# A change to a kernel

A Trainium2 kernel in Tile. Each change is traced through the code before it is run; then its result is given, and at the end why.

## The inputs

From the reference program:

~~~python
D_MODEL = 1024
BATCH = 1
SEQ = 512
DEPTH = 1
HEAD_DIM = 64
RWKV_HEADS = 12
RWKV_WIDTH = RWKV_HEADS * HEAD_DIM
DECAY_LORA = 64
ICLR_LORA = 64
GATE_LORA = 128
ATTN_GROUPS = ((128, 1), (512, 4), (2048, 16))
HEADS_PER_GROUP = 4
ATTN_HEADS = HEADS_PER_GROUP * len(ATTN_GROUPS)
ATTN_WIDTH = ATTN_HEADS * HEAD_DIM
ATTN_OUT_WIDTH = HEADS_PER_GROUP * HEAD_DIM
ATTN_BLOCK = 128
ROPE_THETA = 10000.0
D_FF = -(-8 * D_MODEL // (3 * 256)) * 256
SHIFT_WIDTH = 3 * RWKV_WIDTH + DECAY_LORA + ICLR_LORA + GATE_LORA
IN_WIDTH = SHIFT_WIDTH + 3 * ATTN_WIDTH + 2 * D_MODEL
NORM_EPS = 1e-6
GN_EPS = 64e-5
kernel_name = "hybrid_rwkv7_dilated_attn_gated_block"
_drawn_inputs = setup_inputs
def setup_inputs(seed: int = 0) -> dict:
    key = jax.random.key(seed)
    ks = iter(jax.random.split(key, 32))
    f32 = jnp.float32
    nrm = lambda shape, sc: jax.random.normal(next(ks), shape, f32) * sc
    L, D, RW = DEPTH, D_MODEL, RWKV_WIDTH
    return {
        "x": nrm((BATCH, SEQ, D), 1.0),
        "c": nrm((BATCH, D), 1.0),
        "w_ada": nrm((L, D, 6 * D), 0.5 * D ** -0.5),
        "b_ada": nrm((L, 6 * D), 0.02),
        "g_pre_mix": 1.0 + nrm((L, D), 0.05),
        "g_post_mix": 1.0 + nrm((L, D), 0.05),
        "w_in": nrm((L, D, IN_WIDTH), D ** -0.5),
        "mu_shift": jax.random.uniform(next(ks), (L, SHIFT_WIDTH), f32, 0.0, 1.0),
        "w0": jax.random.uniform(next(ks), (L, RW), f32, -5.0, -0.5),
        "w2": nrm((L, DECAY_LORA, RW), 0.1 * DECAY_LORA ** -0.5),
        "a0": nrm((L, RW), 0.5),
        "a2": nrm((L, ICLR_LORA, RW), 0.5 * ICLR_LORA ** -0.5),
        "g2": nrm((L, GATE_LORA, RW), GATE_LORA ** -0.5),
        "k_k": 0.85 + nrm((L, RW), 0.05),
        "k_a": 1.0 + nrm((L, RW), 0.05),
        "r_k": nrm((L, RWKV_HEADS, HEAD_DIM), 0.1),
        "lnx_w": 1.0 + nrm((L, RW), 0.05),
        "lnx_b": nrm((L, RW), 0.02),
        "w_a": nrm((L, RW, D), RW ** -0.5),
        "w_b": nrm((L, ATTN_OUT_WIDTH, D), ATTN_OUT_WIDTH ** -0.5),
        "w_out": nrm((L, D, D), D ** -0.5),
        "g_pre_ffn": 1.0 + nrm((L, D), 0.05),
        "g_post_ffn": 1.0 + nrm((L, D), 0.05),
        "w_ffn_in": nrm((L, D, 2 * D_FF), D ** -0.5),
        "w_ffn_out": nrm((L, D_FF, D), D_FF ** -0.5),
    }
def setup_inputs(seed=0):
    import zlib
    import numpy as np
    out = dict(_drawn_inputs(seed))
    spreads = {}
    factors = {'g_post_mix': 3.384,
     'w2': 8.0,
     'k_k': 3.272,
     'k_a': 2.807,
     'lnx_w': 4.983,
     'lnx_b': 8.0,
     'g_pre_ffn': 2.806,
     'g_post_ffn': 4.11}
    for name, (base, spread) in spreads.items():
        noise = np.random.default_rng([zlib.crc32(name.encode()), seed]).standard_normal(out[name].shape)
        drawn = base * np.exp(spread * noise) if base else spread * noise
        out[name] = __import__('jax').numpy.asarray(drawn.astype(out[name].dtype))
    for name, factor in factors.items():
        out[name] = (out[name] * factor).astype(out[name].dtype)
    return out
~~~

## The kernel

This version passes the check below. Parts that the changes do not touch are left out, as marked.

~~~python
import math
from contextlib import ExitStack
import numpy as np
import concourse.bass as bass
import concourse.tile as tile
from concourse import mybir
from concourse._compat import with_exitstack
F32 = mybir.dt.float32
F32R = mybir.dt.float32r
AF = mybir.ActivationFunctionType
ALU = mybir.AluOpType
AX = mybir.AxisListType
PSUM = bass.MemoryType.PSUM
DRAM = bass.MemoryType.DRAM
P = 128
D = 1024
S = 512
KT = D // P
NTT = S // P
HD = 64
NPAIR = 6
GP = 3
NCH = 8
C = 64
DFF = 2816
NF = DFF // P
KAPPA = math.exp(-0.5)
NEG = -1.0e30
EPS = 1e-6
GN_EPS = 64e-5
V_MU = 0
V_W0, V_A0, V_KK, V_KA, V_RK, V_LW, V_LB = (20 + 6 * i for i in range(7))
V_BADA = 62
V_GM = 110
V_GF = 118
V_PM = 126
V_PF = 134
NV = 142
C_ID = 0
C_BO = 128
C_MS = 256
C_MI = 320
NC1 = 384
A_COS = 0
A_SIN = 512
# ... lines 46 to 49 left out
W_RK = 0
W_ATT = 14
W_GATE = 32
W_AB = 48
W_OUT = 56
W_FI = 64
W_FO = W_FI + 2 * NF
NW = W_FO + NF
@with_exitstack
def block_kernel(ctx, tc, x, vec, cst, cst2, cst3, crow, ada, win0, lora, wts, out):
    nc = tc.nc
    V, A, G = nc.vector, nc.scalar, nc.gpsimd
    const = ctx.enter_context(tc.tile_pool(name="const", bufs=1))
    wp = ctx.enter_context(tc.tile_pool(name="wp", bufs=2))
    pp = ctx.enter_context(tc.tile_pool(name="pp", bufs=1, space=PSUM))
    NB = {"mm": 3, "b": 2, "c": 2, "y": 1}
    dp = ctx.enter_context(tc.tile_pool(name="dp", bufs=1, space=DRAM))
    cnt = [0]
    def nm(s):
        cnt[0] += 1
        return f"{s}_{cnt[0]}"
    def bank(tag="b"):
        return pp.tile([P, 512], F32, tag=tag, name=nm("ps"), bufs=NB[tag])
    def r32(ap):
        return ap.bitcast(F32)
    def mm(o, l, r, start, stop):
        return nc.tensor.matmul(o, l, r, start=start, stop=stop)
    def split(hi, lo, src):
        A.copy(hi, src)
        V.tensor_tensor(out=lo, in0=src, in1=r32(hi), op=ALU.subtract)
    def weights(i, pool=None):
        with tc.high_priority():
            raw = wp.tile([P, 1024], F32, tag="raw", name=nm("raw"), bufs=3)
            nc.sync.dma_start(raw, wts[i])
            if pool is None:
                hi = wp.tile([P, 1024], F32R, tag="hi", name=nm("hi"))
                lo = wp.tile([P, 1024], F32R, tag="lo", name=nm("lo"))
            else:
                hi = pool.tile([P, 1024], F32R, tag="hx", name=nm("hx"), bufs=6)
                lo = pool.tile([P, 1024], F32R, tag="lx", name=nm("lx"), bufs=6)
            split(hi, lo, raw)
        return hi, lo
    def mm3(o, wh, wl, ah, al, start, stop):
        mm(o, wh, ah, start, False)
        mm(o, wh, al, False, False)
        mm(o, wl, ah, False, stop)
    vc = const.tile([P, NV], F32, name="vc")
    cs1 = const.tile([P, NC1], F32, name="cs1")
    small = const.tile([P, 64], F32, name="small")
    ident = cs1[:, C_ID:C_ID + P]
# ... lines 100 to 102 left out
    scanmask = const.tile([P, 520], mybir.dt.bfloat16, name="scanmask")
# ... lines 104 to 109 left out
    omu = const.tile([P, 20], F32, name="omu")
    oka = const.tile([P, 6], F32, name="oka")
    silur = const.tile([P, D], F32, name="silur")
    modv = const.tile([P, 48], F32, name="modv")
    nc.scalar.dma_start(silur, crow.to_broadcast([P, D]))
    A.activation(silur, silur, AF.Silu)
    def vcol(base, i):
        return vc[:, base + i:base + i + 1]
    def rstd_of(pool, ss, n, width, eps):
        t = pool.tile([P, width], F32, tag="rstd", name=nm("rstd"), bufs=2)
        A.activation(t, ss, AF.Sqrt, scale=1.0 / n, bias=eps)
        V.reciprocal(t, t)
        return t
    def ada_col(pool, tag, bufs, i, eng):
        aw = pool.tile([P, D], F32, tag=tag, name=nm("aw"), bufs=bufs)
        eng.dma_start(aw, ada[i])
        V.scalar_tensor_tensor(out=aw, in0=aw, scalar=1.0, in1=silur, op0=ALU.mult, op1=ALU.mult, accum_out=modv[:, i:i + 1])
    def ada_comb(q, gbase, comb, banks):
        cols = slice(8 * q, 8 * q + 8)
        V.tensor_tensor(out=modv[:, cols], in0=modv[:, cols], in1=vc[:, V_BADA + 8 * q:V_BADA + 8 * q + 8], op=ALU.add)
        V.tensor_tensor(out=modv[:, cols], in0=modv[:, cols], in1=vc[:, gbase:gbase + 8], op=ALU.mult)
        for h in range(2):
            ps = bank(banks)
            for j in range(4):
                i = 8 * q + 4 * h + j
                mm(ps[:, j * P:(j + 1) * P], modv[:, i:i + 1].to_broadcast([P, P]), ident, True, True)
            A.copy(comb[:, h * 512:(h + 1) * 512], ps)
    d_gate = [dp.tile([P, S], F32, name=f"d_gate{i}") for i in range(16)]
    d_z = [dp.tile([P, S], F32, name=f"d_z{i}") for i in range(6)]
    d_o = [dp.tile([P, S], F32, name=f"d_o{i}") for i in range(2)]
    d_q, d_k, d_v = ([[dp.tile([P, S], F32, name=f"d_{n}{g}{i}") for i in range(2)] for g in range(3)] for n in "qkv")
    phA = ExitStack()
    hp_ = phA.enter_context(tc.tile_pool(name="hp", bufs=1))
    hh = hp_.tile([P, KT, S], F32R, name="hh")
    hl = hp_.tile([P, KT, S], F32R, name="hl")
    cs2 = hp_.tile([P, NC2], F32, name="cs2")
    tp = phA.enter_context(tc.tile_pool(name="tp", bufs=10))
    phR = ExitStack()
    lp = phR.enter_context(tc.tile_pool(name="lp", bufs=1))
    lw_h = lp.tile([P, S], F32R, name="lw_h")
    lw_l = lp.tile([P, S], F32R, name="lw_l")
    lg_h = lp.tile([P, S], F32R, name="lg_h")
    lg_l = lp.tile([P, S], F32R, name="lg_l")
    def tmp(tag="t", bufs=None):
        return tp.tile([P, 520], F32, tag=tag, name=nm("t"), bufs=bufs)
    def shift_evac(ps, ci, dst):
        t = tmp()[:, 0:S]
        A.activation(t, ps, AF.Copy, scale=omu[:, ci:ci + 1])
        V.tensor_copy(dst[:, 0:1], t[:, 0:1])
        V.scalar_tensor_tensor(out=dst[:, 1:S], in0=ps[:, 0:S - 1], scalar=vcol(V_MU, ci), in1=t[:, 1:S], op0=ALU.mult, op1=ALU.add)
    def gemm_in(i):
        wh, wl = weights(i)
        ps = bank("mm")
        for k in range(KT):
            w = slice(k * P, (k + 1) * P)
            mm3(ps, wh[:, w], wl[:, w], hh[:, k, :], hl[:, k, :], k == 0, k == KT - 1)
        return ps
    def perm_view(t):
        return t.rearrange("p (r l) -> p l r", r=4)
    def nat_view(t):
        return t.rearrange("p (l r) -> p l r", r=4)
    def spill_qk(ps, g, hp, dst):
        sh = tmp("tg", 3)[:, 0:S]
        V.stream_shuffle(sh, ps, [i ^ 16 for i in range(32)])
        t1 = tmp("tg", 3)[:, 0:S]
        V.tensor_tensor(out=t1, in0=ps, in1=cs2[:, A_COS:A_COS + S], op=ALU.mult)
        V.tensor_tensor(out=sh, in0=sh, in1=cs2[:, A_SIN:A_SIN + S], op=ALU.mult)
        if g == 0:
            V.tensor_tensor(out=t1, in0=t1, in1=sh, op=ALU.add)
            G.dma_start(dst, t1)
        else:
            o = tmp("tg", 3)[:, 0:S]
            V.tensor_tensor(out=perm_view(o), in0=nat_view(t1), in1=nat_view(sh), op=ALU.add)
            G.dma_start(dst, o)
    pend = []
    ada_next = [16]
    def flush():
        while pend:
            pend.pop(0)()
    def spill_v(ps, g, dst):
        vt = tmp("tg", 3)[:, 0:S]
        A.copy(vt, ps)
        def rest():
            pt = bank("mm")
            for t in range(NTT):
                src = vt[:, t * P:(t + 1) * P] if g == 0 else vt.rearrange("p (l r) -> p r l", r=4)[:, t, :]
                nc.tensor.transpose(pt[:, t * P:(t + 1) * P], src, ident)
            o = tmp("tg", 3)[:, 0:S]
            A.copy(o, pt)
            G.dma_start(dst, o)
        pend.append(rest)
    def filler(i):
        ps = gemm_in(i)
        if ada_next[0] < 40:
            ada_col(wp, "raw", 3, ada_next[0], nc.sync)
            ada_next[0] += 1
        flush()
        return ps
    def att_group(g):
        for hp in range(2):
            spill_v(filler(W_ATT + g * 6 + 4 + hp), g, d_v[g][hp])
        for hp in range(2):
            spill_qk(filler(W_ATT + g * 6 + hp), g, hp, d_q[g][hp])
            spill_qk(filler(W_ATT + g * 6 + 2 + hp), g, hp, d_k[g][hp])
    with ExitStack() as ph0:
        p0 = ph0.enter_context(tc.tile_pool(name="p0", bufs=1))
        xt = [p0.tile([P, D], F32, name=f"x{i}") for i in range(NTT)]
        junk = p0.tile([P, D], F32, name="junk")
        for i in range(NTT):
            nc.sync.dma_start(xt[i], x[i * P:(i + 1) * P, :])
            ss = p0.tile([P, 1], F32, tag="ss", name=nm("ss"), bufs=4)
            if i % 2 == 0:
                A.activation(junk, xt[i], AF.Square, accum_out=ss)
            else:
                V.scalar_tensor_tensor(out=junk, in0=xt[i], scalar=1.0, in1=xt[i], op0=ALU.mult, op1=ALU.mult, accum_out=ss)
            rs = rstd_of(p0, ss, D, 1, eps_rms)
            V.tensor_scalar(out=xt[i], in0=xt[i], scalar1=rs, scalar2=None, op0=ALU.mult)
        nc.scalar.dma_start(vc, vec)
        nc.scalar.dma_start(cs1, cst)
        acc6 = [bank(t) for t in ("mm", "mm", "mm", "c", "c", "y")]
        for j in range(KT):
            for q in range(2):
                ada_col(p0, "aw", 4, 8 * q + j, nc.sync)
            raw = wp.tile([P, 1024], F32, tag="raw", name=nm("raw"), bufs=3)[:, 0:768]
            nc.sync.dma_start(raw, win0[j])
            md = p0.tile([P, 2], F32, tag="md", name=nm("md"), bufs=2)
            V.tensor_tensor(out=md, in0=modv[:, j:j + 9:8], in1=vc[:, V_BADA + j:V_BADA + j + 9:8], op=ALU.add)
            V.scalar_tensor_tensor(out=md[:, 1:2], in0=md[:, 1:2], scalar=1.0, in1=vcol(V_GM, j), op0=ALU.add, op1=ALU.mult)
            pt = bank()
            for i in range(NTT):
                nc.tensor.transpose(pt[:, i * P:(i + 1) * P], xt[i][:, j * P:(j + 1) * P], ident)
            hf = p0.tile([P, S], F32, tag="hf", name=nm("hf"), bufs=2)
            A.activation(hf, pt, AF.Identity, scale=md[:, 1:2], bias=md[:, 0:1])
            split(hh[:, j, :], hl[:, j, :], hf)
            hi = wp.tile([P, 1024], F32R, tag="hi", name=nm("hi"))[:, 0:768]
            lo = wp.tile([P, 1024], F32R, tag="lo", name=nm("lo"))[:, 0:768]
            split(hi, lo, raw)
            for ct in range(6):
                w = slice(ct * P, (ct + 1) * P)
                mm3(acc6[ct], hi[:, w], lo[:, w], hh[:, j, :], hl[:, j, :], j == 0, j == KT - 1)
        V.tensor_scalar(out=omu, in0=vc[:, V_MU:V_MU + 20], scalar1=-1.0, scalar2=1.0, op0=ALU.mult, op1=ALU.add)
        V.tensor_scalar(out=oka, in0=vc[:, V_KA:V_KA + 6], scalar1=-1.0, scalar2=1.0, op0=ALU.mult, op1=ALU.add)
        t = tmp()[:, 0:S]
        shift_evac(acc6[0], 18, t)
        A.activation(t[0:64], t[0:64], AF.Tanh)
        split(lw_h, lw_l, t)
        t = tmp()[:, 0:S]
        shift_evac(acc6[1], 19, t)
        A.activation(t, t, AF.Sigmoid)
        split(lg_h, lg_l, t)
        k0_first = []
        for p in range(GP):
            k0 = tmp()[:, 0:S]
            shift_evac(acc6[2 + p], 6 + p, k0)
            k0_first.append(k0)
        r_first = tmp()[:, 0:S]
        shift_evac(acc6[5], 0, r_first)
    nc.scalar.dma_start(cs2, cst2)
    rp = phR.enter_context(tc.tile_pool(name="rp", bufs=1))
    def rwkv_group(gi):
        p0i = gi * GP
        raw = wp.tile([P, 1024], F32, tag="raw", name=nm("raw"), bufs=3)
        nc.sync.dma_start(raw[:, 0:768], lora[gi])
        l_h = lp.tile([P, 384], F32R, tag="l_h", name=nm("l_h"))
        l_l = lp.tile([P, 384], F32R, tag="l_l", name=nm("l_l"))
        split(l_h, l_l, raw[:, 0:384])
        g_h = lp.tile([P, 384], F32R, tag="g_h", name=nm("g_h"), bufs=2)
        g_l = lp.tile([P, 384], F32R, tag="g_l", name=nm("g_l"), bufs=2)
        split(g_h, g_l, raw[:, 384:768])
        k0s, rn_in = [], []
        ssq = rp.tile([P, GP, 8], F32, tag="ssq", name=nm("ssq"))
        for p in range(GP):
            pi = p0i + p
            if gi == 0:
                k0 = k0_first[p]
            else:
                k0 = tmp()[:, 0:S]
                shift_evac(gemm_in(W_RK + 5 + p), 6 + pi, k0)
            k0s.append(k0)
            sq = tmp()[:, 0:S]
            A.activation(sq, k0, AF.Square, scale=vcol(V_KK, pi))
            pss = bank()
            for t in range(NTT):
                mm(pss[:, 2 * t:2 * t + 2], sq[:, t * P:(t + 1) * P], blockones[:, 0:P:64], True, True)
            V.tensor_scalar(out=ssq[:, p, :], in0=pss[:, 0:8], scalar1=1e-24, scalar2=None, op0=ALU.max)
        rnt = rp.tile([P, GP, 8], F32, tag="rnt", name=nm("rnt"))
        A.activation(rnt, ssq, AF.Sqrt)
        V.reciprocal(rnt, rnt)
        Sg = [None] * GP
        AR = [None] * GP
        BN = [None] * GP
        bonus = [None] * GP
        UV = rp.tile([P, NCH, 2, GP, HD], F32, tag="UV", name=nm("UV"))
        G.memset(UV[0:64], 0.0)
        dg = rp.tile([P, NCH - 1, GP], F32, tag="dg", name=nm("dg"))
        dU = dp.tile([96, 32, 32], F32, tag="dU", name=nm("dU"), bufs=2)
        dUv = dU.rearrange("(p b e c) s t -> p b s e c t", p=GP, b=2, e=2)
        scr = []
        for p in range(GP):
            pi = p0i + p
            cols = slice(p * P, (p + 1) * P)
            sgm = rp.tile([P, 2, NCH, 2 * C], F32, tag="Sg", name=nm("Sg"), bufs=3)
# ... lines 312 to 319 left out
            ps = bank()
            mm3(ps, l_h[64:128, cols], l_l[64:128, cols], lw_h[64:128], lw_l[64:128], True, True)
            A.activation(scr[p][:, 1040:1552], ps, AF.Sigmoid, bias=vcol(V_A0, pi))
        for p in range(GP):
            pi = p0i + p
            sg, ep, a = scr[p][:, 0:520], scr[p][:, 520:1040], scr[p][:, 1040:1552]
            sgv = sg.rearrange("p (c t) -> p c t", t=65)
            V.tensor_tensor_scan(out=sg, data0=scanmask, data1=sg, initial=0.0, op0=ALU.mult, op1=ALU.add)
            mid = rp.tile([P, NCH], F32, tag="mid", name=nm("mid"), bufs=2)
            V.tensor_copy(mid, sgv[:, :, 32])
            V.tensor_tensor(out=sgv, in0=sgv, in1=mid[:, :, None].to_broadcast([P, NCH, 65]), op=ALU.subtract)
            dt_ = rp.tile([P, NCH - 1], F32, tag="dt", name=nm("dt"), bufs=2)
            V.tensor_tensor(out=dt_, in0=sgv[:, 0:7, 64], in1=mid[:, 1:8], op=ALU.add)
            em = sg
            A.activation(ep, sg, AF.Exp, scale=-KAPPA)
            A.activation(em, sg, AF.Exp, scale=KAPPA)
            A.activation(dg[:, :, p], dt_, AF.Exp, scale=-KAPPA)
            epv = ep.rearrange("p (c t) -> p c t", t=65)
            emv = em.rearrange("p (c t) -> p c t", t=65)[:, :, 1:65]
            k0 = k0s[p]
            prn = bank()
            rx = tmp()[:, 0:S]
            A.copy(rx.rearrange("p (a v) -> p a v", v=HD), rnt[:, p, :, None].to_broadcast([P, 8, HD]))
            for t in range(NTT):
                mm(prn[:, t * P:(t + 1) * P], rx[:, t * P:(t + 1) * P], ident, True, True)
            kk = tmp()[:, 0:S]
            V.scalar_tensor_tensor(out=kk, in0=k0, scalar=vcol(V_KK, pi), in1=prn, op0=ALU.mult, op1=ALU.mult)
            def ch(t):
                return t.rearrange("p (c t) -> p c t", t=64)
            ar = rp.tile([P, NCH, 2 * C], F32, tag="AR", name=nm("AR"), bufs=3)
            bk = rp.tile([P, NCH, 2 * C], F32, tag="BK", name=nm("BK"), bufs=3)
            AR[p] = ar
            V.tensor_tensor(out=ar[:, :, 0:C], in0=ch(kk), in1=epv[:, :, 0:64], op=ALU.mult)
            V.tensor_tensor(out=kk, in0=kk, in1=a, op=ALU.mult)
            V.tensor_tensor(out=bk[:, :, 0:C], in0=ch(kk), in1=emv, op=ALU.mult)
            V.tensor_scalar(out=a, in0=a, scalar1=vcol(V_KA, pi), scalar2=oka[:, pi:pi + 1], op0=ALU.mult, op1=ALU.add)
            V.tensor_tensor(out=a, in0=a, in1=k0, op=ALU.mult)
            V.tensor_tensor(out=bk[:, :, C:2 * C], in0=ch(a), in1=emv, op=ALU.mult)
            if pi == 0:
                r = r_first
            else:
                r = tmp()[:, 0:S]
                shift_evac(gemm_in(W_RK + (8 * gi + 2 * p - 1 + gi)), pi, r)
            V.tensor_tensor(out=ar[:, :, C:2 * C], in0=ch(r), in1=epv[:, :, 1:65], op=ALU.mult)
            V.scalar_tensor_tensor(out=r, in0=r, scalar=vcol(V_RK, pi), in1=a, op0=ALU.mult, op1=ALU.mult)
            v = tmp()[:, 0:S]
            shift_evac(gemm_in(W_RK + (8 * gi + 2 * p + gi)), 12 + pi, v)
            pbn = bank()
            mm(pbn, blockones, r, True, True)
            bo = rp.tile([P, S], F32, tag="bonus", name=nm("bonus"), bufs=3)
            V.tensor_tensor(out=bo, in0=v, in1=pbn, op=ALU.mult)
            bonus[p] = bo
            pt = bank()
            for t in range(NTT):
                nc.tensor.transpose(pt[:, t * P:(t + 1) * P], v[:, t * P:(t + 1) * P], ident)
            ptv = pt.rearrange("p (i e w) -> p i e w", i=NTT, e=2)
            for par in range(2):
                A.copy(UV[64:128, par::2, :, p, :], ptv[64 * par:64 * par + 64])
            sgm = Sg[p]
            for c0 in (0, 4):
                for e in range(2):
                    rows = slice(64 * e, 64 * e + 64)
                    ps = bank()
                    psv = ps.rearrange("p (c t) -> p c t", c=4)
                    for c in range(4):
                        mm(psv[:, c, :], bk[rows, c0 + c, :], ar[rows, c0 + c, :], True, True)
# ... lines 386 to 399 left out
        fU = rp.tile([P, 32, 32], F32, tag="yb", name=nm("fU"))
        fT = rp.tile([P, 32, 32], F32, tag="fT", name=nm("fT"))
        fP = rp.tile([P, 1024], F32, tag="tn", name=nm("fP"), bufs=1)
# ... lines 403 to 412 left out
        dT = dp.tile([96, 32, 32], F32, tag="dT", name=nm("dT"), bufs=2)
        dN = dp.tile([96, 32, 32], F32, tag="dN", name=nm("dN"), bufs=2)
# ... lines 415 to 418 left out
        N = rp.tile([P, GP, NCH, C], F32, tag="N", name=nm("N"))
# ... lines 420 to 424 left out
        t1a = rp.tile([32, GP, 16, 32], F32, tag="yb", name=nm("T1"))
        for p in range(GP):
            G.dma_start(t1a[:, p], dTv[p, 0])
        for p in range(GP):
            t1 = t1a[:, p]
            pq = bank("c")
            for e in range(2):
                for c in range(NCH):
                    mm(pq[64 * e + 32:64 * e + 64, c * 32:(c + 1) * 32], Sg[p][0:32, e, c, 32:64], t1[:, e * 8 + c, :], True, True)
            qs = rp.tile([P, NCH, 32], F32, tag="Q", name=nm("Q"), bufs=1)
            pqv = pq[:, 0:256].rearrange("p (c t) -> p c t", c=NCH)
            A.copy(qs[32:64], pqv[32:64])
            V.tensor_copy(qs[96:128], pqv[96:128])
            pn = bank("c")
            for e in range(2):
                hi32 = slice(64 * e + 32, 64 * e + 64)
                for c in range(NCH):
                    mm(pn[64 * e:64 * e + 32, c * 32:(c + 1) * 32], qs[hi32, c, :], N[hi32, p, c, 32:64], True, True)
            pnv = pn[:, 0:256].rearrange("p (c t) -> p c t", c=NCH)
            A.copy(N[0:32, p, :, 32:64], pnv[0:32])
            V.tensor_copy(N[64:96, p, :, 32:64], pnv[64:96])
        yb = rp.tile([P, NTT, 2, GP, HD], F32, tag="yb", name=nm("yb"))
        H = None
        Hs = []
        for c in range(NCH):
            px = bank("c")
            pxv = px[:, 0:GP * HD].rearrange("p (a v) -> p a v", a=GP)
            for p in range(GP):
                for e in range(2):
                    rows = slice(64 * e, 64 * e + 64)
                    if c > 0:
                        mm(pxv[rows, p, :], AR[p][rows, c, 0:C], H[rows, p, :], True, False)
                    mm(pxv[rows, p, :], Sg[p][:, e, c, 0:C], UV[:, c, e, p, :], c == 0, True)
            xs = rp.tile([P, GP, HD], F32, tag="xs", name=nm("xs"), bufs=2)
            A.activation(xs, pxv, AF.Copy, scale=-1.0)
            for e in range(2):
                rows = slice(64 * e, 64 * e + 64)
                pu = bank("c")
                puv = pu[:, 0:GP * HD].rearrange("p (a v) -> p a v", a=GP)
                for p in range(GP):
                    last_mm[0] = mm(puv[0:64, p, :], N[rows, p, c, :], xs[rows, p, :], True, True)
                if e == 0:
                    A.copy(UV[0:64, c, e, :, :], puv[0:64])
                else:
                    V.tensor_copy(UV[0:64, c, e, :, :], puv[0:64])
            if c < NCH - 1:
                ph = bank("c")
                phv = ph[:, 0:GP * HD].rearrange("p (a v) -> p a v", a=GP)
                for p in range(GP):
                    for e in range(2):
                        rows = slice(64 * e, 64 * e + 64)
                        mm(phv[rows, p, :], BN[p][:, c, rows], UV[:, c, e, p, :], True, True)
                Hn = rp.tile([P, GP, HD], F32, tag="H", name=nm("H"), bufs=3)
                db = dg[:, c, :, None].to_broadcast([P, GP, HD])
                if c == 0:
                    V.tensor_tensor(out=Hn, in0=phv, in1=db, op=ALU.mult)
                else:
                    th = rp.tile([P, GP, HD], F32, tag="th", name=nm("th"), bufs=1)
                    V.tensor_tensor(out=th, in0=H, in1=phv, op=ALU.add)
                    V.tensor_tensor(out=Hn, in0=th, in1=db, op=ALU.mult)
            Hs.append(H)
            if c % 2 == 1:
                for e in range(2):
                    rows = slice(64 * e, 64 * e + 64)
                    py = bank("y")
                    for par in range(2):
                        cc = c - 1 + par
                        for p in range(GP):
                            o = py[64 * par:64 * par + 64, p * HD:(p + 1) * HD]
                            if cc > 0:
                                mm(o, AR[p][rows, cc, C:2 * C], Hs[cc][rows, p, :], True, False)
                            mm(o, Sg[p][:, e, cc, C:2 * C], UV[:, cc, e, p, :], cc == 0, True)
                    A.copy(yb[:, c // 2, e, :, :], py[:, 0:GP * HD].rearrange("p (a v) -> p a v", a=GP))
            if c < NCH - 1:
                H = Hn
        st = rp.tile([P, 24], F32, tag="st", name=nm("st"))
        vr = rp.tile([P, 24], F32, tag="vr", name=nm("vr"))
        ybf = yb.rearrange("p i e a v -> p (i e a) v")
        V.tensor_reduce(out=st, in_=ybf, axis=AX.X, op=ALU.add)
        V.tensor_scalar(out=st, in0=st, scalar1=1.0 / HD, scalar2=None, op0=ALU.mult)
        V.tensor_tensor(out=ybf, in0=ybf, in1=st[:, :, None].to_broadcast([P, 24, HD]), op=ALU.subtract)
        for i in range(NTT):
            sqt = rp.tile([P, 1024], F32, tag="tn", name=nm("t"), bufs=1)[:, 0:384]
            A.activation(sqt, yb[:, i].rearrange("p e a v -> p (e a v)"), AF.Square)
            V.tensor_reduce(out=vr[:, 6 * i:6 * i + 6], in_=sqt.rearrange("p (a v) -> p a v", v=HD), axis=AX.X, op=ALU.add)
        A.activation(vr, vr, AF.Sqrt, scale=1.0 / HD, bias=eps_gn)
        V.reciprocal(vr, vr)
        V.tensor_tensor(out=ybf, in0=ybf, in1=vr[:, :, None].to_broadcast([P, 24, HD]), op=ALU.mult)
        for p in range(GP):
            pi = p0i + p
            yn = rp.tile([P, 1024], F32, tag="tn", name=nm("t"), bufs=1)[:, 0:S]
            V.tensor_copy(yn.rearrange("p (i e v) -> p i e v", i=NTT, e=2), yb[:, :, :, p, :])
            pt = bank("c")
            for i in range(NTT):
                nc.tensor.transpose(pt[:, i * P:(i + 1) * P], yn[:, i * P:(i + 1) * P], ident)
            z = bonus[p]
            V.scalar_tensor_tensor(out=z, in0=pt, scalar=vcol(V_LW, pi), in1=bonus[p], op0=ALU.mult, op1=ALU.add)
            pg = bank("c")
            cols_g = slice(p * P, (p + 1) * P)
            mm3(pg, g_h[:, cols_g], g_l[:, cols_g], lg_h, lg_l, True, True)
            V.scalar_tensor_tensor(out=z, in0=z, scalar=vcol(V_LB, pi), in1=pg, op0=ALU.add, op1=ALU.mult)
            G.dma_start(d_z[pi], z)
    def gate_tile(i):
        ps = filler(W_GATE + i)
        g = tmp("tg", 3)[:, 0:S]
        A.activation(g, ps, AF.Sigmoid)
        G.dma_start(d_gate[i], g)
    last_mm = [None]
    rwkv_group(0)
    for g in range(3):
        att_group(g)
    rwkv_group(1)
    NG = 10
    for i in range(NG):
        gate_tile(i)
    phR.close()
    phAtt = ExitStack()
    ap_ = phAtt.enter_context(tc.tile_pool(name="ap", bufs=1))
    cs3 = ap_.tile([P, NC3], F32, name="cs3")
    nc.scalar.dma_start(cs3, cst3)
    qT = [[ap_.tile([P, S], F32, name=f"q{g}{i}") for i in range(2)] for g in range(3)]
    kT = [[ap_.tile([P, S], F32, name=f"k{g}{i}") for i in range(2)] for g in range(3)]
    VN = [ap_.tile([P, NTT, 2, 192], F32, name=f"VN{g}") for g in range(3)]
    for g in range(3):
        G.memset(VN[g][:, :, :, 64:128], 1.0)
        for hp in range(2):
            nc.scalar.dma_start(qT[g][hp], d_q[g][hp])
            nc.scalar.dma_start(kT[g][hp], d_k[g][hp])
            for q in range(2):
                nc.scalar.dma_start(VN[g][:, :, hp, 128 * q:128 * q + 64], d_v[g][hp].rearrange("p (t a b) -> p t a b", t=NTT, a=2)[:, :, q, :])
    mxs = ap_.tile([P, 12, 4], F32, name="mxs")
    Ss = []
    for j in range(4):
        hp, e = j // 2, j % 2
        rows = slice(64 * e, 64 * e + 64)
        sb = ap_.tile([P, 1920], F32, tag="S", name=nm("S"), bufs=4)
# ... lines 561 to 567 left out
        V.scalar_tensor_tensor(out=sb[:, 0:384], in0=b0[:, 0:384], scalar=0.125, in1=cs3[:, A_M0:A_M0 + 384], op0=ALU.mult, op1=ALU.add)
        V.scalar_tensor_tensor(out=sb[:, 384:896].rearrange("p (a b) -> p a b", a=2), in0=b1.rearrange("p (a b) -> p a b", a=2), scalar=0.125,
                               in1=cs3[:, None, A_M0 + 128:A_M0 + 384].to_broadcast([P, 2, 256]), op0=ALU.mult, op1=ALU.add)
# ... lines 571 to 579 left out
        V.tensor_reduce(out=mxs[:, 0:1, j], in_=sb[:, 0:128], axis=AX.X, op=ALU.max)
        V.tensor_reduce(out=mxs[:, 1:4, j], in_=sb[:, 128:896].rearrange("p (a b) -> p a b", a=3), axis=AX.X, op=ALU.max)
        V.tensor_reduce(out=mxs[:, 4:12, j], in_=sb[:, 896:1920].rearrange("p (a b) -> p a b", a=8), axis=AX.X, op=ALU.max)
# ... lines 583 to 586 left out
    r1 = ap_.tile([4, S], F32, name="r1")
    Mn = ap_.tile([4, S], F32, name="Mn")
    A.copy(r1, pr[1][0:4])
    V.tensor_tensor(out=r1, in0=r1, in1=pr[2][0:4], op=ALU.max)
    V.tensor_tensor(out=nat_view(Mn), in0=nat_view(pr[0][0:4]), in1=perm_view(r1), op=ALU.max)
# ... lines 592 to 595 left out
    negM = ap_.tile([P, 8, 4], F32, name="negM")
    V.tensor_scalar(out=negM.rearrange("p a b -> p (a b)"), in0=pb[:, 0:32], scalar1=-1.0, scalar2=None, op0=ALU.mult)
    for hp in range(2):
        pos = []
        for e in range(2):
# ... lines 601 to 610 left out
            for blk in range(4):
# ... lines 612 to 616 left out
                ptS = ap_.tile([P, 512], F32, tag="PT", name=nm("PT"), bufs=4)
# ... lines 618 to 629 left out
            for t in range(4):
# ... lines 631 to 633 left out
                elif t == 1:
                    blks = [(0, 0, 1), (1, 0, 2)]
                else:
                    blks = [(t - 1, 1, 2 * (t - 2)), (t, 1, 2 * (t - 2) + 1)]
                for (kt_, pi, bi) in blks:
                    mm(ov, VN[0][:, kt_, hp, vsl], pts[pi][:, bi * P:(bi + 1) * P], False, t == 3 and kt_ == 3)
            pos.append(po)
        den = ap_.tile([P, S], F32, tag="den", name=nm("den"))
        A.copy(den[64:128], pos[0][64:128])
        A.copy(den[0:64], pos[1][0:64])
        V.reciprocal(den, den)
        oo = ap_.tile([P, S], F32, tag="oo", name=nm("oo"))
        V.tensor_tensor(out=nat_view(oo[0:64]), in0=perm_view(pos[0][0:64]), in1=perm_view(den[64:128]), op=ALU.mult)
        V.tensor_tensor(out=nat_view(oo[64:128]), in0=perm_view(pos[1][64:128]), in1=perm_view(den[0:64]), op=ALU.mult)
        G.dma_start(d_o[hp], oo)
    with tc.issue_after(last_mm[0].ins if hasattr(last_mm[0], "ins") else last_mm[0]):
        for i in range(NG, 16):
            gate_tile(i)
    phAtt.close()
    phA.close()
    xp = ctx.enter_context(tc.tile_pool(name="xp", bufs=1))
    comb_f = xp.tile([P, D], F32, name="comb_f")
    modf = xp.tile([P, 16], F32, name="modf")
    x2 = [xp.tile([P, D], F32, name=f"x2_{i}") for i in range(NTT)]
    h2p = ctx.enter_context(tc.tile_pool(name="h2p", bufs=1, side="right"))
    h2h = h2p.tile([P, KT, S], F32R, name="h2h")
    h2l = h2p.tile([P, KT, S], F32R, name="h2l")
    phO = ExitStack()
    mp = phO.enter_context(tc.tile_pool(name="mp", bufs=1))
    mh = mp.tile([P, KT, S], F32R, name="mh")
    ml = mp.tile([P, KT, S], F32R, name="ml")
    with ExitStack() as phZ:
        zp = phZ.enter_context(tc.tile_pool(name="zp", bufs=1))
        zh = zp.tile([P, 8, S], F32R, name="zh")
        zl = zp.tile([P, 8, S], F32R, name="zl")
        def ztmp(src):
            t = zp.tile([P, S], F32, tag="t", name=nm("t"), bufs=8)
            nc.scalar.dma_start(t, src)
            return t
# ... lines 673 to 688 left out
    op_ = phO.enter_context(tc.tile_pool(name="op", bufs=1))
    comb_m = op_.tile([P, D], F32, name="comb_m")
    ada_comb(2, V_PM, comb_m, "b")
    V.tensor_tensor(out=modf, in0=modv[:, 24:40], in1=vc[:, V_BADA + 24:V_BADA + 40], op=ALU.add)
    V.scalar_tensor_tensor(out=modf[:, 8:16], in0=modf[:, 8:16], scalar=1.0, in1=vc[:, V_GF:V_GF + 8], op0=ALU.add, op1=ALU.mult)
    def natural_gemm(w0, nk, ah, al, tail, pool):
        accs = [[bank("mm"), bank("mm")], [bank("mm"), bank("c")], [bank("c"), bank("y")], [bank("b"), bank("b")]]
        def part(k, wh, wl, i):
            t = slice(i * P, (i + 1) * P)
            for (l, w, first, last) in ((ah, wh, True, False), (al, wh, False, False), (ah, wl, False, True)):
                for h in range(2):
                    mm(accs[i][h], l[:, k, t], w[:, h * 512:(h + 1) * 512], k == 0 and first, k == nk - 1 and last)
# ... lines 701 to 709 left out
    def post_norm(pool, acc, comb, res, dst):
        ss = pool.tile([P, 2], F32, tag="ss2", name=nm("ss2"), bufs=2)
        jk = pool.tile([P, 512], F32, tag="jk", name=nm("jk"), bufs=2)
        for h in range(2):
            A.activation(jk, acc[h], AF.Square, accum_out=ss[:, h:h + 1])
        V.tensor_tensor(out=ss[:, 0:1], in0=ss[:, 0:1], in1=ss[:, 1:2], op=ALU.add)
        rs = rstd_of(pool, ss[:, 0:1], D, 1, eps_rms)
        for h in range(2):
            w = slice(h * 512, (h + 1) * 512)
            t = pool.tile([P, 512], F32, tag="pn", name=nm("pn"), bufs=2)
            V.scalar_tensor_tensor(out=t, in0=acc[h], scalar=rs, in1=comb[:, w], op0=ALU.mult, op1=ALU.mult)
            V.tensor_tensor(out=dst[:, w], in0=res[:, w], in1=t, op=ALU.add)
    xns = []
    for i, acc in natural_gemm(W_OUT, KT, mh, ml, 4, op_):
        post_norm(op_, acc, comb_m, x2[i], x2[i])
        s1 = op_.tile([P, 1], F32, tag="s1", name=nm("s1"), bufs=2)
        xn = op_.tile([P, D], F32, tag="xn", name=nm("xn"), bufs=2)
        A.activation(xn, x2[i], AF.Square, accum_out=s1)
        rs = rstd_of(op_, s1, D, 1, eps_rms)
        V.tensor_scalar(out=xn, in0=x2[i], scalar1=rs, scalar2=None, op0=ALU.mult)
        xns.append(xn)
        if i % 2 == 1:
            t0 = (i - 1) * P
            for j2 in range(KT // 2):
# ... lines 734 to 738 left out
                for jj in range(2):
                    j = 2 * j2 + jj
                    hf = op_.tile([P, 256], F32, tag="hf2", name=nm("hf2"), bufs=2)
# ... lines 742 to 745 left out
                    split(h2h[:, j, t0:t0 + 256], h2l[:, j, t0:t0 + 256], hf)
    def ffn_mm(ps, w, t):
        wh, wl = w
        for k in range(KT):
            ws = slice(k * P, (k + 1) * P)
            mm3(ps[:, t], wh[:, ws], wl[:, ws], h2h[:, k, t], h2l[:, k, t], k == 0, k == KT - 1)
# ... lines 752 to 757 left out
    fp = ctx.enter_context(tc.tile_pool(name="fp", bufs=1))
    fh = fp.tile([P, NF, S], F32R, name="fh")
    fl = fp.tile([P, NF, S], F32R, name="fl")
    def ffn_evac(i, pu, pg):
        u = fp.tile([P, S], F32, tag="u", name=nm("u"), bufs=3)
        A.activation(u, pu, AF.Silu)
        V.tensor_tensor(out=u, in0=u, in1=pg, op=ALU.mult)
        split(fh[:, i, :], fl[:, i, :], u)
    ffn_evac(0, b0[0], b0[1])
    ffn_evac(1, b0[2], b0[3])
    ep_ = ctx.enter_context(tc.tile_pool(name="ep", bufs=1))
# ... lines 769 to 777 left out
    for i, acc in natural_gemm(W_FO, NF, fh, fl, 2, None):
        ot = ep_.tile([P, D], F32, tag="aw2", name=nm("ot"), bufs=3)
# ... lines 780 to 808 left out
def _layouts(i):
    w_in = i["w_in"][0]
    def cols(v):
        return v.reshape(-1, P).T
# ... lines 813 to 815 left out
    ada = i["w_ada"][0].T.reshape(48, P, D)
    qd = np.arange(HD)
    dim = 16 * (qd // 32) + qd % 16 + 32 * ((qd % 32) // 16)
    pm = (np.arange(12)[:, None] * HD + dim[None, :]).reshape(-1)
    q0 = 2560
    wq, wk, wv = w_in[:, q0:q0 + 768][:, pm], w_in[:, q0 + 768:q0 + 1536][:, pm], w_in[:, q0 + 1536:q0 + 2304]
    g_of = lambda w, g: w[:, 256 * g:256 * g + 256]
    att = [np.concatenate([g_of(wq, g), g_of(wk, g), g_of(wv, g)], 1) for g in range(3)]
    def ct(w):
        k = w.shape[0] // P
        n = w.shape[1] // P
        return w.reshape(k, P, n, P).transpose(2, 1, 0, 3).reshape(n, P, k * P)
    r, k, v = ct(w_in[:, 0:768]), ct(w_in[:, 768:1536]), ct(w_in[:, 1536:2304])
    lora_in = ct(w_in[:, 2304:2560])
    first = [lora_in[0], lora_in[1], k[0], k[1], k[2], r[0]]
    win0 = np.stack(first, 1).reshape(P, 6, KT, P).transpose(2, 0, 1, 3).reshape(KT, P, 768)
    rk = [v[0], r[1], v[1], r[2], v[2], k[3], k[4], k[5]]
    for p in range(3, 6):
        rk += [r[p], v[p]]
    fi = ct(i["w_ffn_in"][0])
    fi = np.stack([fi[:NF], fi[NF:]], 1).reshape(2 * NF, P, 1024)
    ab = np.concatenate([ct(i["w_a"][0]), ct(i["w_b"][0])], 2)
    wts = np.concatenate([np.stack(rk), ct(att[0]), ct(att[1]), ct(att[2]), ct(w_in[:, 4864:6912]), ab,
                          i["w_out"][0].reshape(KT, P, D), fi, i["w_ffn_out"][0].reshape(NF, P, D)], 0)
    up = np.concatenate([i["w2"][0], i["a2"][0]], 0)
# ... lines 841 to 843 left out
    res = dict(x=i["x"][0], vec=vec, cst=c1, cst2=c2, cst3=c3, crow=i["c"], ada=ada, win0=win0, lora=lora, wts=wts)
    return {n: np.ascontiguousarray(a, dtype=np.float32) for n, a in res.items()}
def kernel(**inputs):
    import concourse.bacc as _bacc
# ... lines 848 to 853 left out
    for n, a in arrays.items():
        feeds[f"in_{n}_dram"] = a
        args[n] = nc.dram_tensor(f"in_{n}_dram", a.shape, _mybir.dt.from_np(a.dtype), kind="ExternalInput").ap()
    o = nc.dram_tensor("out_0_dram", (S, D), _mybir.dt.float32, kind="ExternalOutput").ap()
# ... lines 858 to 862 left out
~~~

## The check

Each version is built for the chip and then run in the instruction-level simulator with its race detector on. The run must end, and the outputs must be finite and agree with the reference within bounds. A version can fail by a data race, a semaphore race, a deadlock, NaN or inf, wrong values, a read of memory that it has not written, or a refusal by the build. The simulator fills memory that was never written with NaN and refuses most reads of bytes that still belong to an earlier tile. Tile gives a tile its slot at its first write; tiles of one tag take their slots in the order in which the code first writes them, while other ready work may be reordered; a deadlock over slots is found when the kernel is built.

## Change 1, to the kernel above

~~~diff
--- before.py
+++ after.py
@@ -55,6 +55,11 @@
 W_FI = 64
 W_FO = W_FI + 2 * NF
 NW = W_FO + NF
+RK_ORDER = [(a, p) for p in range(6) for a in "vrk" if not (a == "k" and p < 3) and (a, p) != ("r", 0)]
+SEQ = ["v0 r1 v1 r2 v2",
+       "G0 G1 G2 G3 G4 G5 k3 k4 k5 G6 G7 G8 G9 r3 v3 r4 v4 r5 v5",
+       "V0 Q0 K0 V1 Q1 K1 V2 Q2 K2 V3 Q3 K3 V4 Q4 K4 V5 Q5 K5 A24",
+       "G10 G11 G12 G13 G14 G15"]
 @with_exitstack
 def block_kernel(ctx, tc, x, vec, cst, cst2, cst3, crow, ada, win0, lora, wts, out):
     nc = tc.nc
@@ -143,7 +148,7 @@
     hh = hp_.tile([P, KT, S], F32R, name="hh")
     hl = hp_.tile([P, KT, S], F32R, name="hl")
     cs2 = hp_.tile([P, NC2], F32, name="cs2")
-    tp = phA.enter_context(tc.tile_pool(name="tp", bufs=10))
+    tp = phA.enter_context(tc.tile_pool(name="tp", bufs=9))
     phR = ExitStack()
     lp = phR.enter_context(tc.tile_pool(name="lp", bufs=1))
     lw_h = lp.tile([P, S], F32R, name="lw_h")
@@ -151,9 +156,9 @@
     lg_h = lp.tile([P, S], F32R, name="lg_h")
     lg_l = lp.tile([P, S], F32R, name="lg_l")
     def tmp(tag="t", bufs=None):
-        return tp.tile([P, 520], F32, tag=tag, name=nm("t"), bufs=bufs)
+        return tp.tile([P, S], F32, tag=tag, name=nm("t"), bufs=bufs)
     def shift_evac(ps, ci, dst):
-        t = tmp()[:, 0:S]
+        t = tmp("ts", 2)[:, 0:S]
         A.activation(t, ps, AF.Copy, scale=omu[:, ci:ci + 1])
         V.tensor_copy(dst[:, 0:1], t[:, 0:1])
         V.scalar_tensor_tensor(out=dst[:, 1:S], in0=ps[:, 0:S - 1], scalar=vcol(V_MU, ci), in1=t[:, 1:S], op0=ALU.mult, op1=ALU.add)
@@ -200,17 +205,9 @@
         pend.append(rest)
     def filler(i):
         ps = gemm_in(i)
-        if ada_next[0] < 40:
-            ada_col(wp, "raw", 3, ada_next[0], nc.sync)
-            ada_next[0] += 1
         flush()
         return ps
-    def att_group(g):
-        for hp in range(2):
-            spill_v(filler(W_ATT + g * 6 + 4 + hp), g, d_v[g][hp])
-        for hp in range(2):
-            spill_qk(filler(W_ATT + g * 6 + hp), g, hp, d_q[g][hp])
-            spill_qk(filler(W_ATT + g * 6 + 2 + hp), g, hp, d_k[g][hp])
+    rkv = {}
     with ExitStack() as ph0:
         p0 = ph0.enter_context(tc.tile_pool(name="p0", bufs=1))
         xt = [p0.tile([P, D], F32, name=f"x{i}") for i in range(NTT)]
@@ -249,23 +246,26 @@
                 mm3(acc6[ct], hi[:, w], lo[:, w], hh[:, j, :], hl[:, j, :], j == 0, j == KT - 1)
         V.tensor_scalar(out=omu, in0=vc[:, V_MU:V_MU + 20], scalar1=-1.0, scalar2=1.0, op0=ALU.mult, op1=ALU.add)
         V.tensor_scalar(out=oka, in0=vc[:, V_KA:V_KA + 6], scalar1=-1.0, scalar2=1.0, op0=ALU.mult, op1=ALU.add)
-        t = tmp()[:, 0:S]
+        t = tmp("ts", 2)[:, 0:S]
         shift_evac(acc6[0], 18, t)
         A.activation(t[0:64], t[0:64], AF.Tanh)
         split(lw_h, lw_l, t)
-        t = tmp()[:, 0:S]
+        t = tmp("ts", 2)[:, 0:S]
         shift_evac(acc6[1], 19, t)
         A.activation(t, t, AF.Sigmoid)
         split(lg_h, lg_l, t)
-        k0_first = []
         for p in range(GP):
-            k0 = tmp()[:, 0:S]
-            shift_evac(acc6[2 + p], 6 + p, k0)
-            k0_first.append(k0)
-        r_first = tmp()[:, 0:S]
-        shift_evac(acc6[5], 0, r_first)
+            rkv["k", p] = tmp()[:, 0:S]
+            shift_evac(acc6[2 + p], 6 + p, rkv["k", p])
+        rkv["r", 0] = tmp()[:, 0:S]
+        shift_evac(acc6[5], 0, rkv["r", 0])
     nc.scalar.dma_start(cs2, cst2)
     rp = phR.enter_context(tc.tile_pool(name="rp", bufs=1))
+    def rkv_tile(kind, pi):
+        ci = {"r": 0, "k": 6, "v": 12}[kind] + pi
+        ps = gemm_in(W_RK + RK_ORDER.index((kind, pi)))
+        rkv[kind, pi] = tmp()[:, 0:S]
+        shift_evac(ps, ci, rkv[kind, pi])
     def rwkv_group(gi):
         p0i = gi * GP
         raw = wp.tile([P, 1024], F32, tag="raw", name=nm("raw"), bufs=3)
@@ -276,17 +276,11 @@
         g_h = lp.tile([P, 384], F32R, tag="g_h", name=nm("g_h"), bufs=2)
         g_l = lp.tile([P, 384], F32R, tag="g_l", name=nm("g_l"), bufs=2)
         split(g_h, g_l, raw[:, 384:768])
-        k0s, rn_in = [], []
         ssq = rp.tile([P, GP, 8], F32, tag="ssq", name=nm("ssq"))
         for p in range(GP):
             pi = p0i + p
-            if gi == 0:
-                k0 = k0_first[p]
-            else:
-                k0 = tmp()[:, 0:S]
-                shift_evac(gemm_in(W_RK + 5 + p), 6 + pi, k0)
-            k0s.append(k0)
-            sq = tmp()[:, 0:S]
+            k0 = rkv["k", pi]
+            sq = tmp("ts", 2)[:, 0:S]
             A.activation(sq, k0, AF.Square, scale=vcol(V_KK, pi))
             pss = bank()
             for t in range(NTT):
@@ -336,34 +330,28 @@
             A.activation(dg[:, :, p], dt_, AF.Exp, scale=-KAPPA)
             epv = ep.rearrange("p (c t) -> p c t", t=65)
             emv = em.rearrange("p (c t) -> p c t", t=65)[:, :, 1:65]
-            k0 = k0s[p]
-            prn = bank()
-            rx = tmp()[:, 0:S]
-            A.copy(rx.rearrange("p (a v) -> p a v", v=HD), rnt[:, p, :, None].to_broadcast([P, 8, HD]))
-            for t in range(NTT):
-                mm(prn[:, t * P:(t + 1) * P], rx[:, t * P:(t + 1) * P], ident, True, True)
-            kk = tmp()[:, 0:S]
-            V.scalar_tensor_tensor(out=kk, in0=k0, scalar=vcol(V_KK, pi), in1=prn, op0=ALU.mult, op1=ALU.mult)
+            k0 = rkv["k", pi]
+            r, v = rkv["r", pi], rkv["v", pi]
             def ch(t):
                 return t.rearrange("p (c t) -> p c t", t=64)
             ar = rp.tile([P, NCH, 2 * C], F32, tag="AR", name=nm("AR"), bufs=3)
             bk = rp.tile([P, NCH, 2 * C], F32, tag="BK", name=nm("BK"), bufs=3)
             AR[p] = ar
-            V.tensor_tensor(out=ar[:, :, 0:C], in0=ch(kk), in1=epv[:, :, 0:64], op=ALU.mult)
-            V.tensor_tensor(out=kk, in0=kk, in1=a, op=ALU.mult)
-            V.tensor_tensor(out=bk[:, :, 0:C], in0=ch(kk), in1=emv, op=ALU.mult)
+            prn = bank()
+            rx = bk.rearrange("p c t -> p (c t)")[:, 0:S]
+            A.copy(rx.rearrange("p (a v) -> p a v", v=HD), rnt[:, p, :, None].to_broadcast([P, 8, HD]))
+            for t in range(NTT):
+                mm(prn[:, t * P:(t + 1) * P], rx[:, t * P:(t + 1) * P], ident, True, True)
+            kk = ar[:, :, C:2 * C]
+            V.scalar_tensor_tensor(out=kk, in0=ch(k0), scalar=vcol(V_KK, pi), in1=ch(prn), op0=ALU.mult, op1=ALU.mult)
+            V.tensor_tensor(out=ar[:, :, 0:C], in0=kk, in1=epv[:, :, 0:64], op=ALU.mult)
+            V.tensor_tensor(out=kk, in0=kk, in1=ch(a), op=ALU.mult)
+            V.tensor_tensor(out=bk[:, :, 0:C], in0=kk, in1=emv, op=ALU.mult)
             V.tensor_scalar(out=a, in0=a, scalar1=vcol(V_KA, pi), scalar2=oka[:, pi:pi + 1], op0=ALU.mult, op1=ALU.add)
             V.tensor_tensor(out=a, in0=a, in1=k0, op=ALU.mult)
             V.tensor_tensor(out=bk[:, :, C:2 * C], in0=ch(a), in1=emv, op=ALU.mult)
-            if pi == 0:
-                r = r_first
-            else:
-                r = tmp()[:, 0:S]
-                shift_evac(gemm_in(W_RK + (8 * gi + 2 * p - 1 + gi)), pi, r)
             V.tensor_tensor(out=ar[:, :, C:2 * C], in0=ch(r), in1=epv[:, :, 1:65], op=ALU.mult)
             V.scalar_tensor_tensor(out=r, in0=r, scalar=vcol(V_RK, pi), in1=a, op0=ALU.mult, op1=ALU.mult)
-            v = tmp()[:, 0:S]
-            shift_evac(gemm_in(W_RK + (8 * gi + 2 * p + gi)), 12 + pi, v)
             pbn = bank()
             mm(pbn, blockones, r, True, True)
             bo = rp.tile([P, S], F32, tag="bonus", name=nm("bonus"), bufs=3)
@@ -431,7 +419,7 @@
             for e in range(2):
                 for c in range(NCH):
                     mm(pq[64 * e + 32:64 * e + 64, c * 32:(c + 1) * 32], Sg[p][0:32, e, c, 32:64], t1[:, e * 8 + c, :], True, True)
-            qs = rp.tile([P, NCH, 32], F32, tag="Q", name=nm("Q"), bufs=1)
+            qs = rp.tile([P, NCH * 32], F32, tag="xs", name=nm("Q"), bufs=2).rearrange("p (c t) -> p c t", t=32)
             pqv = pq[:, 0:256].rearrange("p (c t) -> p c t", c=NCH)
             A.copy(qs[32:64], pqv[32:64])
             V.tensor_copy(qs[96:128], pqv[96:128])
@@ -455,7 +443,7 @@
                     if c > 0:
                         mm(pxv[rows, p, :], AR[p][rows, c, 0:C], H[rows, p, :], True, False)
                     mm(pxv[rows, p, :], Sg[p][:, e, c, 0:C], UV[:, c, e, p, :], c == 0, True)
-            xs = rp.tile([P, GP, HD], F32, tag="xs", name=nm("xs"), bufs=2)
+            xs = rp.tile([P, NCH * 32], F32, tag="xs", name=nm("xs"), bufs=2)[:, 0:GP * HD].rearrange("p (a v) -> p a v", a=GP)
             A.activation(xs, pxv, AF.Copy, scale=-1.0)
             for e in range(2):
                 rows = slice(64 * e, 64 * e + 64)
@@ -479,9 +467,8 @@
                 if c == 0:
                     V.tensor_tensor(out=Hn, in0=phv, in1=db, op=ALU.mult)
                 else:
-                    th = rp.tile([P, GP, HD], F32, tag="th", name=nm("th"), bufs=1)
-                    V.tensor_tensor(out=th, in0=H, in1=phv, op=ALU.add)
-                    V.tensor_tensor(out=Hn, in0=th, in1=db, op=ALU.mult)
+                    V.tensor_tensor(out=Hn, in0=H, in1=phv, op=ALU.add)
+                    V.tensor_tensor(out=Hn, in0=Hn, in1=db, op=ALU.mult)
             Hs.append(H)
             if c % 2 == 1:
                 for e in range(2):
@@ -530,13 +517,29 @@
         A.activation(g, ps, AF.Sigmoid)
         G.dma_start(d_gate[i], g)
     last_mm = [None]
+    def run(seq):
+        for item in seq.split():
+            kind, n = item[0], int(item[1:])
+            if kind in "rkv":
+                rkv_tile(kind, n)
+            elif kind == "G":
+                gate_tile(n)
+            elif kind == "V":
+                spill_v(filler(W_ATT + (n // 2) * 6 + 4 + n % 2), n // 2, d_v[n // 2][n % 2])
+            elif kind == "Q":
+                spill_qk(filler(W_ATT + (n // 2) * 6 + n % 2), n // 2, n % 2, d_q[n // 2][n % 2])
+            elif kind == "K":
+                spill_qk(filler(W_ATT + (n // 2) * 6 + 2 + n % 2), n // 2, n % 2, d_k[n // 2][n % 2])
+            elif kind == "A":
+                for _ in range(n):
+                    ada_col(wp, "raw", 3, ada_next[0], nc.sync)
+                    ada_next[0] += 1
+        flush()
+    run(SEQ[0])
     rwkv_group(0)
-    for g in range(3):
-        att_group(g)
+    run(SEQ[1])
     rwkv_group(1)
-    NG = 10
-    for i in range(NG):
-        gate_tile(i)
+    run(SEQ[2])
     phR.close()
     phAtt = ExitStack()
     ap_ = phAtt.enter_context(tc.tile_pool(name="ap", bufs=1))
@@ -647,8 +650,7 @@
         V.tensor_tensor(out=nat_view(oo[64:128]), in0=perm_view(pos[1][64:128]), in1=perm_view(den[0:64]), op=ALU.mult)
         G.dma_start(d_o[hp], oo)
     with tc.issue_after(last_mm[0].ins if hasattr(last_mm[0], "ins") else last_mm[0]):
-        for i in range(NG, 16):
-            gate_tile(i)
+        run(SEQ[3])
     phAtt.close()
     phA.close()
     xp = ctx.enter_context(tc.tile_pool(name="xp", bufs=1))
@@ -829,9 +831,7 @@
     lora_in = ct(w_in[:, 2304:2560])
     first = [lora_in[0], lora_in[1], k[0], k[1], k[2], r[0]]
     win0 = np.stack(first, 1).reshape(P, 6, KT, P).transpose(2, 0, 1, 3).reshape(KT, P, 768)
-    rk = [v[0], r[1], v[1], r[2], v[2], k[3], k[4], k[5]]
-    for p in range(3, 6):
-        rk += [r[p], v[p]]
+    rk = [dict(r=r, k=k, v=v)[a][p] for a, p in RK_ORDER]
     fi = ct(i["w_ffn_in"][0])
     fi = np.stack([fi[:NF], fi[NF:]], 1).reshape(2 * NF, P, 1024)
     ab = np.concatenate([ct(i["w_a"][0]), ct(i["w_b"][0])], 2)
~~~

### Trace

1. The hunks in order.
 - Module constants: `RK_ORDER` and `SEQ`.
 - `tp` goes from bufs 10 to 9. `tmp` goes from 520 to 512 columns. `shift_evac` uses the new tag "ts", bufs 2.
 - `filler` loses its `ada_col`; `att_group` is removed; dict `rkv` is added.
 - The phase-0 evacuations use "ts" for the two lora temporaries and "t" for k0..k2 and r0.
 - `rkv_tile` is new. In `rwkv_group`, k0 comes from `rkv` and `sq` moves to "ts".
 - The pair body places `rx` in `bk` and `kk` in `ar[:, :, C:2*C]`, and takes r and v from `rkv`.
 - `qs` joins tag "xs" (256 columns, bufs 2), and `xs` widens to 256.
 - `th` is gone: `Hn` is computed in place.
 - `run(seq)` drives the order, and the G10..G15 tail is `run(SEQ[3])`.
 - `_layouts` builds `rk` from `RK_ORDER`.

2. Weight indices. `RK_ORDER` for p=0 gives v0. p=1 gives v1 r1, and p=2 gives v2 r2. p=3..5 each give v r k. That is 1+2+2+9 = 14 entries, so `W_ATT = 14` still holds. The host writes `dict(r=r, k=k, v=v)[a][p]` in the same order that `RK_ORDER.index((kind, pi))` reads. k0..k2 and r0 stay in `win0`, whose `first` list is unchanged. `ci` is pi, 6+pi or 12+pi, matching the removed calls. Indices agree.

3. Coverage of the sequences. `SEQ[0]` makes v0 r1 v1 r2 v2; with phase 0 this gives r, k, v for 0..2 before `rwkv_group(0)`. `SEQ[1]` makes k3..k5 and r, v for 3..5 before `rwkv_group(1)`. Gates: 0..9 in `SEQ[1]`, 10..15 in `SEQ[3]`. V, Q and K each run 0..5. V3 gives g=1, hp=1, tile 14+6+4+1 = 25, destination `d_v[1][1]`, as `att_group` had. K5 gives 14+12+2+1 = 29, also the old tile. "A24" parses to 24 trips, `ada_next` 16 to 39, which are the modv columns 16:40 that `ada_comb(2,...)` and `modf` read later. Nothing lacks a writer.

4. Is a deferred transpose lost? `spill_v` appends `rest`; the Q item that follows each V calls `filler`, which runs `flush()` after its gemm. V5 is flushed by Q5, and `run` ends with `flush()`. The "tg" tiles: vt, then o in `rest`, then sh, t1, o of `spill_qk`, three slots in order. vt is freed by the transposes of `rest`, already traced when t1 wants a slot. "mm": the gemm bank plus `pt` is two of three.

5. Slots of tag "t". First writes: k0 k1 k2 r0, then v0 r1 v1 r2 v2, exactly nine for bufs 9. Does group 0 need a tenth? Printed lines use "ts" for `sq`, `bk` for `rx`, and `ar` for `kk`; none asks for "t". The tenth, k3, needs k0 to be released: its last reader is `V.tensor_tensor(out=a, in0=a, in1=k0...)` of p=0, traced earlier. k4, k5, r3, v3, r4, v4, r5, v5 need eight more, and every group-0 reader of r, k and v precedes them in trace order. Group 1 then reads nine live tiles and allocates none.
 Lines 312 to 319 and 386 to 399 are left out; whether they call `tmp` is not visible.

6. Can "ts" with two slots lock up? In phase 0, `t = tmp("ts", 2)` is outer, and `shift_evac` allocates an inner one that is written first. Inner takes one slot, outer the other at `V.tensor_copy(dst[:, 0:1], ...)`. The inner is freed by the STT and the outer by `split`. For the second pair the next inner needs only the first inner back, and the next outer needs the first outer after its split.
 Could k3's inner "ts" tile wait on k0's release while holding what group 0 needs? Group 0 takes "ts" only for `sq` p=0..2, traced before k3, and first writes keep tag order. Group 0 takes banks "b", "c", "y" in printed lines, never "mm". No cycle.

7. `rx` in `bk`. `bk.rearrange("p c t -> p (c t)")[:, 0:S]` is contiguous: the first 4 chunks of 128. A.copy writes 512 columns, four matmuls read them into `prn`, and V reads `prn` for `kk`. `bk[:, :, 0:C]` is written afterwards and depends on `kk`, hence on those matmuls; Tile also tracks the write-after-read on the tile. `bk[:, :, C:2*C]` comes later still. Both halves are rewritten over all eight chunks, so no `rx` value remains.

8. `kk` in `ar`. STT: out [P,8,64], `ch(k0)` [P,8,64], `ch(prn)` [P,8,64]. Only one tensor input is from PSUM, as the Trainium skill's PSUM page requires for VectorE. Then `ar[:, :, 0:C]` = kk·ep[0:64] in the disjoint half; kk·=`ch(a)` in place, same address per element; `bk[:, :, 0:C]` = kk·em. `a` is rescaled only after that. Finally `ar[:, :, C:2*C]` = r·ep[1:65] overwrites kk after its last read. The old arithmetic results.

9. r and v reads. r is scaled in place after `ar` has taken its product, then read by `mm(pbn, blockones, r...)`. v is read by `bo` and by the transposes. Both are finished for the pair before reuse.

10. `qs` and `xs`. Tag "xs" order: Q0 Q1 Q2 xs0..xs7. Q2 waits for the pn matmuls of p=0, traced before it; xs0 waits for Q1's. Rows 32:64 and 96:128 are written, and the same `hi32` rows are read. `xs` is the first 192 of 256 columns viewed as [P,3,64], matching `pxv`, and all of it is written by the activation. No unwritten column is read.

11. `Hn` in place. First op Hn = H + phv, second Hn = Hn·db; a tracked same-engine dependency. Slots: at c=3, H4 needs H1, whose last reads are px, the add at c=1 and py at c=1, all traced before. At c=5, H6 needs H3, last read by py at c=3. At c=6, H7 needs H4, last read in c=4 and py c=5. Three slots suffice.

12. Space in the rp phase, in bytes per partition. tp: 13·2080 = 27040 becomes 14·2048 = 28672, +1632. rp: Q -1024, th -768, xs +512. Net +352. The printed total:
 - const 568+1536+256+1040+80+24+4096+192 = 7792; wp 12288+16384 = 28672.
 - hp 32768 plus cs2 4096 if it is cos and sin only = 36864; tp 28672.
 - lp 8192+3072+6144 = 17408.
 - rp: ssq and rnt 192, UV 12288, dg 84, Sg 24576, mid and dt 120, AR and BK 24576, bonus 6144, yb 6144, fT 4096, tn 4096, N 6144, xs 2048, H 2304, st and vr 192 = 93004.
 Sum 212412. Rounding the small tiles to 32 bytes adds 68: 212480. The Trainium skill's SBUF page gives about 208 KiB usable, 212992, which leaves 512. The left-out lines (NC2, a BN tile, constants) could add to this, but a separate BN of 12288 would already have overflowed the old version, at 212060 before rounding. It fits by the visible count, narrowly.

13. Other phases. p0 holds about 41 KiB where rp holds 91, so +1632 is harmless. In the attention phase the printed tiles come to 102000+90432 = 192432 plus cs3 and left-out tiles; the exact total cannot be formed.

14. "raw" and `issue_after`. The 24 ada tiles are each freed by their own STT. `last_mm` is set in group 1, before `SEQ[2]` and the tail gates, so the NoSync edges still point backwards. The attention loads of `d_q`, `d_k`, `d_v` follow their DRAM writes as tracked tile accesses.

15. Weighing. No ordering fault, unwritten read or changed value appears. The remaining risks are the 512-byte SBUF margin and a hidden `tmp()` call inside the pair loop. The riskiest new access is `rx` living in `bk`; it is closed by `V.scalar_tensor_tensor(out=kk, in0=ch(k0), ..., in1=ch(prn), ...)`, which must follow the matmuls before `bk` is overwritten. The forecast is a pass, with a build refusal over space as the next candidate.

Verdict before the run: it passes the check (chance of passing: 83 in 100).

### Result

The version passed the check.

## Why change 1 passed

A near version was refused by the build:

~~~text
ValueError: Not enough space for pool "rp" with 92.09375 kb per partition, max_allocated=0 in MemoryType.SB. There was 88.71875 kb per partition left
  Pool allocated at kernel.py:263
  line 860, in kernel: block_kernel(tc, out=o, **args)
~~~

From that version to this one (the hunks that bear on the fault; one other is left out):

~~~diff
--- before.py
+++ after.py
@@ -149,5 +149,5 @@
     hl = hp_.tile([P, KT, S], F32R, name="hl")
     cs2 = hp_.tile([P, NC2], F32, name="cs2")
-    tp = phA.enter_context(tc.tile_pool(name="tp", bufs=10))
+    tp = phA.enter_context(tc.tile_pool(name="tp", bufs=9))
     phR = ExitStack()
     lp = phR.enter_context(tc.tile_pool(name="lp", bufs=1))
@@ -157,5 +157,5 @@
     lg_l = lp.tile([P, S], F32R, name="lg_l")
     def tmp(tag="t", bufs=None):
-        return tp.tile([P, 520], F32, tag=tag, name=nm("t"), bufs=bufs)
+        return tp.tile([P, S], F32, tag=tag, name=nm("t"), bufs=bufs)
     def shift_evac(ps, ci, dst):
         t = tmp("ts", 2)[:, 0:S]
@@ -420,5 +420,5 @@
                 for c in range(NCH):
                     mm(pq[64 * e + 32:64 * e + 64, c * 32:(c + 1) * 32], Sg[p][0:32, e, c, 32:64], t1[:, e * 8 + c, :], True, True)
-            qs = rp.tile([P, NCH, 32], F32, tag="Q", name=nm("Q"), bufs=1)
+            qs = rp.tile([P, NCH * 32], F32, tag="xs", name=nm("Q"), bufs=2).rearrange("p (c t) -> p c t", t=32)
             pqv = pq[:, 0:256].rearrange("p (c t) -> p c t", c=NCH)
             A.copy(qs[32:64], pqv[32:64])
@@ -444,5 +444,5 @@
                         mm(pxv[rows, p, :], AR[p][rows, c, 0:C], H[rows, p, :], True, False)
                     mm(pxv[rows, p, :], Sg[p][:, e, c, 0:C], UV[:, c, e, p, :], c == 0, True)
-            xs = rp.tile([P, GP, HD], F32, tag="xs", name=nm("xs"), bufs=2)
+            xs = rp.tile([P, NCH * 32], F32, tag="xs", name=nm("xs"), bufs=2)[:, 0:GP * HD].rearrange("p (a v) -> p a v", a=GP)
             A.activation(xs, pxv, AF.Copy, scale=-1.0)
             for e in range(2):
@@ -468,7 +468,6 @@
                     V.tensor_tensor(out=Hn, in0=phv, in1=db, op=ALU.mult)
                 else:
-                    th = rp.tile([P, GP, HD], F32, tag="th", name=nm("th"), bufs=1)
-                    V.tensor_tensor(out=th, in0=H, in1=phv, op=ALU.add)
-                    V.tensor_tensor(out=Hn, in0=th, in1=db, op=ALU.mult)
+                    V.tensor_tensor(out=Hn, in0=H, in1=phv, op=ALU.add)
+                    V.tensor_tensor(out=Hn, in0=Hn, in1=db, op=ALU.mult)
             Hs.append(H)
             if c % 2 == 1:
~~~

The tightest place is SBUF while `rp` is open beside `tp`, `lp`, `hp`, `wp` and `const`. The near version's message gives both sides: `rp` needed 92.09375 KiB (94304 bytes) with 88.71875 KiB (90848) left, 3456 short.

The differing lines recover 3808 bytes. `tp` held ten "t", two "ts" and three "tg" tiles of 2080 bytes, 31200. With `bufs=9` and `tp.tile([P, S], ...)` it holds fourteen of 2048, 28672, so 93376 are left. `rp` loses "Q" (1024) and `th` (768), and "xs" grows by 512, so it needs 93024. The margin is 352 bytes. Putting back any one of the saving edits overflows it: the tenth buffer costs 2048 at the new width, the 520-column width 448, `th` 768, the separate "Q" with the narrower "xs" 512.

The savings are also sound. Nine "t" tiles are exactly k, r and v for three pairs, because `rx` sits in `bk`, `kk` sits in `ar[:, :, C:2*C]`, and `sq` uses "ts". `qs` ends its life before its slot is needed by a later "xs" tile, and `Hn` is updated element by element in place. The deciding rule, that a pool must fit in what is left, comes from the message.

On a chip. No chip run of this version is shown, and a pass in the simulator leaves that open.

The trace in hindsight. Step 12 decided it, with step 5 supporting the nine slots. Its `rp` sum of 93004, rounded up by 20, is 93024, exactly what the message implies.
Step 12, "which leaves 512": the margin is 352; left-out or overhead bytes take 160 more.
Step 13, "p0 holds about 41 KiB": `xt` 16384, `junk` 4096, "aw" 16384 and "hf" 4096 give 40960 bytes, about 40 KiB with the small tiles.
Steps 5 and 12 rested on left-out lines (a hidden `tmp()`, `NC2`, a BN tile). The result settles that the space fits and no slot deadlock exists.

To carry over. When a change merges scratch tiles and resizes pools near the SBUF limit, add up every open pool in bytes with bufs and padding. Then count the tiles of each shrunken tag that are live at once, and check the last read of each tile whose slot or bytes are reused.
